# Index-step query residuals moved from the Vector engine to GpSimd, with their own completion semaphore

A Trainium2 kernel in raw Bass, reviewed for correctness before it was run.

## The reference

~~~python
import jax, jax.numpy as jnp
from jax import lax
import numpy as np
D_MODEL = 1024
BATCH = 1
SEQ = 1024
DEPTH = 2
DEC_BATCH = 1
DEC_SEQ = 64
PAST_LEN = 256
CHUNK = 64
MIX_W = D_MODEL
W_A = MIX_W // 2
W_B = MIX_W - W_A
HD_A = 64
N_HEADS_A = W_A // HD_A
N_KV_A = 2
N_IDX = 4
IDX_DIM = 64
MAX_TOPK = 256
HD_B = 128
N_HEADS_B = W_B // HD_B
Q_BLOCK = 128
ROPE_THETA = 10000.0
EPS = 1e-6
IDX_SCALE = (IDX_DIM ** -0.5) * (N_IDX ** -0.5)
IN_SIZES = (W_A, N_KV_A * HD_A, N_KV_A * HD_A, W_A,
            N_IDX * IDX_DIM, IDX_DIM, N_IDX,
            W_B, W_B, W_B, W_B)
IN_W = sum(IN_SIZES)
kernel_name = 'hymba_dsa_retention_stream_step'
def split_cols(p):
    out = []
    o = 0
    for n in IN_SIZES:
        out.append(p[..., o:o + n])
        o += n
    return out
def rms_norm(x, g):
    xf = x.astype(jnp.float32)
    y = xf * lax.rsqrt(jnp.mean(xf * xf, axis=-1, keepdims=True) + EPS)
    return (y * g.astype(jnp.float32)).astype(x.dtype)
def rope(x, pos):
    d = x.shape[-1]
    half = d // 2
    inv = ROPE_THETA ** (-jnp.arange(half, dtype=jnp.float32) * 2.0 / d)
    ang = pos.astype(jnp.float32)[:, None] * inv[None, :]
    cos = jnp.cos(ang)[None, :, None, :]
    sin = jnp.sin(ang)[None, :, None, :]
    xf = x.astype(jnp.float32)
    x1, x2 = xf[..., :half], xf[..., half:]
    return jnp.concatenate([x1 * cos - x2 * sin, x2 * cos + x1 * sin], axis=-1).astype(x.dtype)
def chunk_limit(pos):
    return (pos // CHUNK + 1) * CHUNK
def dsa_attention(q, qi, wi, pos, k, v, ki):
    B, T = q.shape[0], q.shape[1]
    S = k.shape[1]
    topk = min(MAX_TOPK, S // 4)
    qb = min(Q_BLOCK, T)
    nb = T // qb
    key_pos = jnp.arange(S, dtype=jnp.int32)
    def blocks(a):
        return jnp.moveaxis(a.reshape((B, nb, qb) + a.shape[2:]), 1, 0)
    def one_block(args):
        q_b, qi_b, wi_b, pos_b = args
        lim = chunk_limit(pos_b)
        rel = jax.nn.relu(jnp.einsum('bqhd,bsd->bqhs', qi_b, ki).astype(jnp.float32))
        score = jnp.einsum('bqhs,bqh->bqs', rel, wi_b.astype(jnp.float32)) * IDX_SCALE
        score = jnp.where(key_pos[None, None, :] < lim[None, :, None], score, -jnp.inf)
        _, idx = lax.top_k(score, topk)
        valid = idx < lim[None, :, None]
        kg = jax.vmap(lambda a, i: a[i])(k, idx)
        vg = jax.vmap(lambda a, i: a[i])(v, idx)
        qg = q_b.reshape(B, qb, N_KV_A, N_HEADS_A // N_KV_A, HD_A)
        logits = jnp.einsum('bqngd,bqknd->bqngk', qg, kg).astype(jnp.float32) * (HD_A ** -0.5)
        logits = jnp.where(valid[:, :, None, None, :], logits, -jnp.inf)
        p = jax.nn.softmax(logits, axis=-1).astype(v.dtype)
        o = jnp.einsum('bqngk,bqknd->bqngd', p, vg)
        return o.reshape(B, qb, N_HEADS_A * HD_A)
    out = lax.map(one_block, (blocks(q), blocks(qi), blocks(wi), pos.reshape(nb, qb)))
    return jnp.moveaxis(out, 0, 1).reshape(B, T, N_HEADS_A * HD_A)
def retention(q, k, v, s0):
    B, T, H, d = q.shape
    c = min(CHUNK, T)
    nc = T // c
    lg = jnp.log1p(-jnp.exp2(-5.0 - jnp.arange(H, dtype=jnp.float32)))
    i = jnp.arange(c, dtype=jnp.float32)
    diff = i[:, None] - i[None, :]
    dmask = jnp.exp(jnp.where(diff >= 0, diff[None] * lg[:, None, None], -jnp.inf))
    q_dec = jnp.exp((i + 1.0)[:, None] * lg[None, :])
    k_dec = jnp.exp((c - 1.0 - i)[:, None] * lg[None, :])
    s_dec = jnp.exp(c * lg)
    def step(s, blk):
        qc, kc, vc = blk
        att = jnp.einsum('bihd,bjhd->bhij', qc, kc) * dmask[None]
        o = (jnp.einsum('bhij,bjhe->bihe', att, vc)
             + jnp.einsum('bihd,bhde->bihe', qc, s) * q_dec[None, :, :, None])
        s = s * s_dec[None, :, None, None] + jnp.einsum('bjhd,bjhe->bhde', kc * k_dec[None, :, :, None], vc)
        return s, o
    def blocks(a):
        return jnp.moveaxis(a.astype(jnp.float32).reshape(B, nc, c, H, d), 1, 0)
    s, o = lax.scan(step, s0.astype(jnp.float32), (blocks(q), blocks(k), blocks(v)))
    return jnp.moveaxis(o, 0, 1).reshape(B, T, H, d), s
def head_group_norm(o):
    mu = jnp.mean(o, axis=-1, keepdims=True)
    var = jnp.mean(jnp.square(o - mu), axis=-1, keepdims=True)
    return (o - mu) * lax.rsqrt(var + EPS)
def trunk_layer(x, c, pos, w_ada, b_ada, g_pre, w_in, w_out, g_post, past):
    B, T, _ = x.shape
    mod = jax.nn.silu(c) @ w_ada + b_ada
    shift, scale, gate = jnp.split(mod, 3, axis=-1)
    h = rms_norm(x, g_pre) * (1.0 + scale[:, None, :]) + shift[:, None, :]
    q_a, k_a, v_a, gate_a, q_i, k_i, w_i, q_b, k_b, v_b, gate_b = split_cols(h @ w_in)
    q_a = rope(q_a.reshape(B, T, N_HEADS_A, HD_A), pos)
    k_a = rope(k_a.reshape(B, T, N_KV_A, HD_A), pos)
    v_a = v_a.reshape(B, T, N_KV_A, HD_A)
    q_i = rope(q_i.reshape(B, T, N_IDX, IDX_DIM), pos)
    k_i = rope(k_i.reshape(B, T, 1, IDX_DIM), pos)[:, :, 0]
    if past is None:
        k_all, v_all, ki_all = k_a, v_a, k_i
        s0 = jnp.zeros((B, N_HEADS_B, HD_B, HD_B), jnp.float32)
    else:
        k_all = jnp.concatenate([past[0], k_a], axis=1)
        v_all = jnp.concatenate([past[1], v_a], axis=1)
        ki_all = jnp.concatenate([past[2], k_i], axis=1)
        s0 = past[3]
    o_a = dsa_attention(q_a, q_i, w_i, pos, k_all, v_all, ki_all)
    q_b = rope(q_b.reshape(B, T, N_HEADS_B, HD_B), pos)
    k_b = rope(k_b.reshape(B, T, N_HEADS_B, HD_B), pos) * (HD_B ** -0.5)
    v_b = v_b.reshape(B, T, N_HEADS_B, HD_B)
    o_b, s_new = retention(q_b, k_b, v_b, s0)
    o_b = head_group_norm(o_b).reshape(B, T, W_B).astype(x.dtype)
    mixed = jnp.concatenate([o_a * jax.nn.silu(gate_a), o_b * jax.nn.silu(gate_b)], axis=-1)
    y = rms_norm(mixed @ w_out, g_post)
    x = x + gate[:, None, :] * y
    return x, (k_a, v_a, k_i, s_new.astype(x.dtype))
def setup_inputs(seed: int = 0) -> dict:
    key = jax.random.key(seed)
    ks = jax.random.split(key, 16)
    f32 = jnp.float32
    D = D_MODEL
    return {
        'x_prompt': jax.random.normal(ks[0], (BATCH, SEQ, D), f32),
        'x_sample': jax.random.normal(ks[1], (DEC_BATCH, DEC_SEQ, D), f32),
        'cache_k_a': jax.random.normal(ks[2], (DEPTH, DEC_BATCH, PAST_LEN, N_KV_A, HD_A), f32),
        'cache_v_a': jax.random.normal(ks[3], (DEPTH, DEC_BATCH, PAST_LEN, N_KV_A, HD_A), f32),
        'cache_kidx_a': jax.random.normal(ks[4], (DEPTH, DEC_BATCH, PAST_LEN, IDX_DIM), f32),
        'state_s_b': 0.5 * jax.random.normal(ks[5], (DEPTH, DEC_BATCH, N_HEADS_B, HD_B, HD_B), f32),
        'c_prompt': jax.random.normal(ks[6], (BATCH, D), f32),
        'c_sample': jax.random.normal(ks[7], (DEC_BATCH, D), f32),
        'w_ada': 0.5 * (D ** -0.5) * jax.random.normal(ks[8], (DEPTH, D, 3 * D), f32),
        'b_ada': 0.02 * jax.random.normal(ks[9], (DEPTH, 3 * D), f32),
        'g_pre': 1.0 + 0.05 * jax.random.normal(ks[10], (DEPTH, D), f32),
        'w_in': (D ** -0.5) * jax.random.normal(ks[11], (DEPTH, D, IN_W), f32),
        'w_out': (MIX_W ** -0.5) * jax.random.normal(ks[12], (DEPTH, MIX_W, D), f32),
        'g_post': 1.0 + 0.05 * jax.random.normal(ks[13], (DEPTH, D), f32),
    }
def reference(x_prompt, x_sample, cache_k_a, cache_v_a, cache_kidx_a, state_s_b,
              c_prompt, c_sample, w_ada, b_ada, g_pre, w_in, w_out, g_post):
    past_len = cache_k_a.shape[2]
    pos_p = jnp.arange(x_prompt.shape[1], dtype=jnp.int32)
    pos_s = past_len + jnp.arange(x_sample.shape[1], dtype=jnp.int32)
    hp, hs = x_prompt, x_sample
    kp, vp, kip, sp = [], [], [], []
    ksm, vsm, kism, ssm = [], [], [], []
    for l in range(DEPTH):
        hp, (k_n, v_n, ki_n, s_n) = trunk_layer(hp, c_prompt, pos_p, w_ada[l], b_ada[l], g_pre[l],
                                                w_in[l], w_out[l], g_post[l], None)
        kp.append(k_n); vp.append(v_n); kip.append(ki_n); sp.append(s_n)
        hs, (k_n, v_n, ki_n, s_n) = trunk_layer(hs, c_sample, pos_s, w_ada[l], b_ada[l], g_pre[l],
                                                w_in[l], w_out[l], g_post[l],
                                                (cache_k_a[l], cache_v_a[l], cache_kidx_a[l], state_s_b[l]))
        ksm.append(k_n); vsm.append(v_n); kism.append(ki_n); ssm.append(s_n)
    return (hp, hs,
            jnp.stack(kp), jnp.stack(vp), jnp.stack(kip), jnp.stack(sp),
            jnp.stack(ksm), jnp.stack(vsm), jnp.stack(kism), jnp.stack(ssm))
_drawn_inputs = setup_inputs
def setup_inputs(seed=0):
    import zlib
    import numpy as np
    out = dict(_drawn_inputs(seed))
    spreads = {}
    factors = {}
    for name, (base, spread) in spreads.items():
        noise = np.random.default_rng([zlib.crc32(name.encode()), seed]).standard_normal(out[name].shape)
        drawn = base * np.exp(spread * noise) if base else spread * noise
        out[name] = __import__('jax').numpy.asarray(drawn.astype(out[name].dtype))
    for name, factor in factors.items():
        out[name] = (out[name] * factor).astype(out[name].dtype)
    return out
~~~

## The kernel before

This version passed the check below.

Parts that the change does not touch are left out, as marked.

~~~python
from contextlib import ExitStack
import numpy as np
import concourse.bass as bass
from concourse import mybir
ALU = mybir.AluOpType
ACT = mybir.ActivationFunctionType
F32 = mybir.dt.float32
F32R = mybir.dt.float32r
BF16 = mybir.dt.bfloat16
I32 = mybir.dt.int32
P = 128
D = 1024
KT = D // P
DEPTH = 2
SEQ = 1024
DEC = 64
PAST = 256
PT_ = SEQ // P
NT = PT_ + 1
SAMPLE = PT_
CHUNK = 64
HD = 64
TURN_QUARTER = 2
QUARTERS = 4
NKV = 2
GROUP = 4
NHB = 4
TOPK = 256
TOPK_S = min(TOPK, (PAST + DEC) // 4)
EPS = 1e-6
ATT_SCALE = HD ** -0.5
IDX_SCALE = 64 ** -0.5 * 4 ** -0.5
BIG = 2.0 ** 100
LOWEST = -3e38
HUGE = 3.4e38
Q_A, K_A, V_A, G_A, Q_I, Q_B, G_END = 0, 512, 640, 768, 1280, 1604, 3652
KIND = ["idx"] + ["ret"] * NHB + ["gate"] + ["att"] * NKV + ["out"] * 2
WIDTH = [324] + [512] * 5 + [384] * 2 + [512] * 2
NCH = len(KIND)
STEPS = DEPTH * NCH * NT
RET0, GATE, ATT0, OUT0, OUT1 = 1, 5, 6, 8, 9
SAMPLE_KEYS = SEQ
KEY_BLOCKS = PT_ + PAST // P + 1
SAMPLE_BLOCK = KEY_BLOCKS - 1
NKEYS = KEY_BLOCKS * P
SEARCHED = list(range(2, NT))
NS = len(SEARCHED)
ON_ACT = [PT_ - 2, PT_ - 1]
ON_DVE = [t for t in SEARCHED if t not in ON_ACT]
COLUMN = {t: n for n, t in enumerate(ON_DVE + ON_ACT)}
ND, NA = len(ON_DVE), len(ON_ACT)
BITS = 32
COUNTS = BITS * ND
# ... lines 54 to 66 left out
ROPE = ordinals(("idx", "ret", "att"))
RET = ordinals(("ret",))
ATT = ordinals(("att",))
GATES = ordinals(("gate",))
HILO = ordinals(("idx", "att"))
ROPE_STEPS = sorted(ROPE)
RET_STEPS = sorted(RET)
HILO_STEPS = sorted(HILO)
ATT_STEPS = sorted(ATT)
# ... lines 76 to 86 left out
SCORE_COLS = score_offset(NT)
assert SCORE_COLS == NT * 512
XLAG = 2
RAW_TILES = [SAMPLE - 2, SAMPLE - 1, SAMPLE]
# ... lines 91 to 141 left out
EXP_SLOT, TURN_SLOT, VALUE_SLOT, COPY_SLOT, BACK_SLOT = 1, 3, 7, 8, 9
# ... lines 143 to 160 left out
FIRST_GROUPS = (0, 2, 1, 3)
ADA_FIRST = [(0, grp, k) for grp in FIRST_GROUPS for k in range(KT)]
ADA_GROUPS = [(0, 4), (0, 5)] + [(l, grp) for l in range(1, DEPTH) for grp in range(6)]
ADA_LATER = [(l, grp, k) for l, grp in ADA_GROUPS for k in range(KT)]
ADA_QUOTA = {**{t: 4 for t in range(3, NT)},
# ... lines 166 to 173 left out
EARLY_GROUPS = [ada_group(t) for t in range(NT) if ada_group(t) is not None]
# ... lines 175 to 190 left out
RAW = raw_items()
RAW_AT = {item: n for n, item in enumerate(RAW)}
# ... lines 193 to 220 left out
TURNS, LOGITS = plan_units()
TURN_AT = {key: n for n, key in enumerate(TURNS)}
IDX_TURN_AT = {("q", g): n for n, g in enumerate(k for k in range(STEPS) if kind(k) == "idx")}
ATT_LOGITS = [key for key in LOGITS if key[0] == "l" and kind(key[1]) == "att"]
LOGITS = [key for key in LOGITS if key not in set(ATT_LOGITS)]
LOGIT_AT = {key: n for n, key in enumerate(LOGITS)}
ATT_LOGIT_AT = {key: n for n, key in enumerate(ATT_LOGITS)}
PART_AT = {part: n for n, part in enumerate((g, p) for g in ATT_STEPS for p in range(len(att_parts(g))))}
RB = 2
RAWS = 3
RELUS = 4
ADA_SLOTS = 5
WS = 2 * KT - 2
LATE = 2 * KT - WS
ADAS = 8
QUOTAS = (4.75, 4.75)
# ... lines 237 to 261 left out
class Ring:
# ... lines 263 to 266 left out
    def bank(self, key):
        return self.banks[self.place(key)[0]]
    def wait_free(self, eng, key):
        slot, turn = self.place(key)
        if turn:
            eng.wait_ge(self.taken[slot], turn)
    def wait_full(self, eng, key):
        slot, turn = self.place(key)
        eng.wait_ge(self.full[slot], turn + 1)
    def wait_taken(self, eng, key):
        slot, turn = self.place(key)
        eng.wait_ge(self.taken[slot], turn + 1)
    def filled(self, ins, key):
        ins.then_inc(self.full[self.place(key)[0]], 1)
    def take(self, ins, key):
        ins.then_inc(self.taken[self.place(key)[0]], 1)
class Stores:
    def __init__(self, sem):
        self.sem, self.issued = sem, 0
    def add(self, dma):
        dma.then_inc(self.sem, 16)
        self.issued += 16
    def wait(self, eng):
        if self.issued:
            eng.wait_ge(self.sem, self.issued)
def build(nc, x_prompt, x_sample, cache_k_a, cache_v_a, cache_kidx_a, state_s_b, c_prompt, c_sample,
          w_ada, b_ada, g_pre, w_in, w_out, g_post,
# ... lines 294 to 296 left out
    with ExitStack() as ctx:
        def sb(name, shape, dt=F32):
            return ctx.enter_context(nc.sbuf_tensor(name, shape, dt))
        def sem(name):
            return ctx.enter_context(nc.semaphore(name))
        mixed_dram = nc.dram_tensor("mixed_dram", (NT, P, D), F32, kind="Internal").ap()
        gates_dram = nc.dram_tensor("gates_dram", (NT, P, 512), F32, kind="Internal").ap()
        x_dram = nc.dram_tensor("x_dram", (NT, P, D), F32, kind="Internal").ap()
# ... lines 305 to 315 left out
        U = sb("U", [P, 6016])
# ... lines 317 to 400 left out
        def bank(name):
            return ctx.enter_context(nc.psum_tensor(name, [P, 512], F32))
# ... lines 403 to 434 left out
        h_lo_ready = sem("h_lo_ready")
        mix_hi_ready = sem("mix_hi_ready")
        proj_done = sem("proj_done")
        proj_taken = sem("proj_taken")
        low_copied = sem("low_copied")
        sample_summed = sem("sample_summed")
        rope_done = sem("rope_done")
        index_weights_ready = sem("index_weights_ready")
        turn_full = [sem(f"turn_full{n}") for n in range(RB)]
        turn_taken = [sem(f"turn_taken{n}") for n in range(RB)]
        queries_high = sem("queries_high")
        queries_split = sem("queries_split")
        keys_high = sem("keys_high")
        keys_split = sem("keys_split")
        cache_high = sem("cache_high")
        cache_split = sem("cache_split")
        first_quarter = sem("first_quarter")
        idx_turned = sem("idx_turned")
        idx_turn_taken = sem("idx_turn_taken")
        logit_full = [sem(f"logit_full{n}") for n in range(RB)]
        logit_taken = [sem(f"logit_taken{n}") for n in range(RB)]
        att_full = [sem(f"att_full{n}") for n in range(3)]
        att_taken = [sem(f"att_taken{n}") for n in range(3)]
        relu_used = sem("relu_used")
        neg_ready = sem("neg_ready")
# ... lines 460 to 487 left out
        logits = Ring(logit_banks, LOGIT_AT, logit_full, logit_taken)
        att_logits = Ring([*logit_banks, spare], ATT_LOGIT_AT, att_full, att_taken)
        def turns_of(g):
            return idx_turns if kind(g) == "idx" else turns
        def ada_row(n):
            return ada_row_idx if n in EARLY_GROUPS else ada_row_ret
        def ring_of(g):
            return att_logits if kind(g) == "att" else logits
        def cache_ordinal(g):
            return sum(1 for k in range(g + 1) if has_cache_turn(k))
        def splits_before(g):
            return sum(1 for k in HILO if k < g)
        def hidden_half(l, t, u):
            return 2 * (l * NT + t) + u
        def tokens(t):
            return P if t < SAMPLE else DEC
        def x_slot(n):
            return n % 3
        def x_before(n):
            return [m for m in range(n) if x_slot(m) == x_slot(n)]
        def xt(n):
            return third_input if n < NT and x_slot(n) == 2 else xt_slots[x_slot(n)]
        def turned_raw(l, t):
            return l == 0 or t in RAW_TILES
        def diagonal_ordinal(l, t):
            return t if l == 0 else NT + (l - 1) * len(RAW_TILES) + RAW_TILES.index(t)
        def diagonal(l, t):
            return (late_diagonal if l else root_diagonal)[:, t % 2, :]
        def wait_x(eng, n):
            eng.wait_ge(x_landed[x_slot(n)], 16 * (len(x_before(n)) + 1))
        def xn(l, t):
            return xn_slots[t % xns(l)]
# ... lines 520 to 529 left out
        def out_ordinal(g):
            l = lct(g)[0]
            return 1 + (RET[g] + l * NKV * NT if g in RET else (l + 1) * NHB * NT + ATT[g])
        def keys_stored_before(g):
            return 16 * sum(1 for k in HILO if k < g and ROPE[k] % 2 == ROPE[g] % 2)
        def x_ordinal(l, t):
            return (l + 1) * NT + t
        def wait_keys_free(eng, g):
            n = HILO[g]
            last_use = n - n % NT - 2 if n % NT < SAMPLE else n - NT
            for m in {n - 2, last_use}:
                if m >= 0:
                    j = HILO_STEPS[m]
                    t = lct(j)[2]
                    if kind(j) == "att" or t in SEARCHED:
                        held = valid_keys(t) if kind(j) == "idx" else blocks_of(t)[1] * P
                        ring_of(j).wait_full(eng, ("l", j, 3, len(key_parts(held)) - 1))
        def wait_cache_free(eng, g):
            if HILO[g] >= NT:
                j = HILO_STEPS[HILO[g] - NT + 1]
                n = valid_keys(SAMPLE) if kind(j) == "idx" else blocks_of(SAMPLE)[1] * P
                ring_of(j).wait_full(eng, ("l", j, 3, len(key_parts(n)) - 1))
        def raw_value(n):
            return 16 * sum(2 if RAW[m][0] == "w" and KIND[RAW[m][1] // KT % NCH] == "att" else 1
# ... lines 554 to 556 left out
        def _(sp):
# ... lines 558 to 624 left out
            for i in range(-1, STEPS + 2):
# ... lines 626 to 694 left out
                if kind(i - 1) == "att":
# ... lines 696 to 702 left out
                    else:
                        sp.wait_ge(masks_done, l * NS + SEARCHED.index(6) + 1)
                    a = 256 * (c - ATT0)
                    sp.dma_start(gate_in[:, n % 2, :], gates_dram[t, :, a:a + 256]).then_inc(gate_landed[n % 2], 16)
# ... lines 707 to 744 left out
        def _(pe):
# ... lines 746 to 759 left out
            def project(g, quarter):
                C = g // NT
# ... lines 762 to 785 left out
            def dot_keys(i, q):
# ... lines 787 to 800 left out
                for h, p in heads:
                    a, m = parts[p]
                    key = ("l", g, h, p)
                    out, both_halves = ring.bank(key)[:, 0:m], queries[:, HILO[g] % 2, h, :]
                    nc.tensor.matmul(out, both_halves, keys_hi[:, k0 + a:k0 + a + m], start=True, stop=False)
                    ring.filled(nc.tensor.matmul(out, both_halves, keys_lo[:, k0 + a:k0 + a + m],
# ... lines 807 to 814 left out
            def weigh_values(g):
# ... lines 816 to 820 left out
                for p, (a, m) in enumerate(att_parts(g)):
# ... lines 822 to 824 left out
                    for b in range(m // P):
                        kb = a // P + b
                        v = values[:, c - ATT0, first + kb, :]
                        for pair in (0, 1):
                            ins = nc.tensor.matmul(out_bank[HD * pair:HD * pair + HD, 0:256], v,
                                                   probsT[part + pair][:, :, b * P:(b + 1) * P],
                                                   start=(kb == 0), stop=(kb == nblk - 1))
                    ins.then_inc(pv_done, 1)
            def turn_back(g):
                pe.wait_ge(out_taken, out_ordinal(g) + 1)
                turn(("o", g), [out_T[:, b * P:(b + 1) * P] for b in (0, 1)])
            def middle(g, q):
                t = lct(g)[2]
                if q == 0 and (kind(g) == "idx" and t in SEARCHED or kind(g) == "att"):
                    pe.wait_ge(queries_split, HILO[g] + 1)
                    pe.wait_ge(keys_split, HILO[g] + 1)
                    if t == SAMPLE:
                        pe.wait_ge(cache_split, cache_ordinal(g))
                values_first = q == QUARTERS - 1
                if att_head(g + 1, q, TURN_SLOT) is not None and not values_first:
                    turn_probs(att_head(g + 1, q, TURN_SLOT), False)
                if dots_at(g + 1, q):
                    dot_keys(g + 1, q)
                if kind(g) == "ret" and q == 1:
                    turns.wait_taken(pe, ("q", g))
                    qk = qkT[:, RET[g] % 3, :]
                    logits.wait_free(pe, ("att", g))
# ... lines 852 to 967 left out
        def _(act):
# ... lines 969 to 986 left out
            squared = []
            def square(src, total, signal, value, dump):
                if squared:
                    act.wait_ge(*squared[-1])
                nc.scalar.activation(dump, src, ACT.Square, scale=D ** -0.5, accum_out=total).then_inc(signal, 1)
                squared.append((signal, value))
            def split_weights(s):
                n = RAW_AT[("w", s)]
                C = s // KT
# ... lines 996 to 1009 left out
            def take_projection(g):
                l, c, t = lct(g)
                act.wait_ge(proj_done, g + 1)
                src = proj[g % 2]
                if kind(g - 1) == "idx" and kind(g) == "ret":
                    act.wait_ge(proj_taken, g)
                if t == SAMPLE:
                    w = WIDTH[c]
                    if g // NT:
                        act.wait_ge(sample_summed, g // NT)
                    act.wait_ge(rope_done, sum(1 for k in ROPE if k < g))
                    if splits_before(g):
                        act.wait_ge(queries_split, splits_before(g))
                        act.wait_ge(keys_split, splits_before(g))
                    nc.scalar.activation(sample_low[:, 0:w], src[DEC:P, 0:w], ACT.Copy).then_inc(low_copied, 1)
                    act.wait_ge(sample_summed, g // NT + 1)
                if kind(g) in ("idx", "ret", "att"):
                    ro = ROPE[g]
                    if ro >= 4:
                        act.wait_ge(rope_done, ro - 3)
                        if ROPE_STEPS[ro - 4] in RET:
                            act.wait_ge(out_full, RET[ROPE_STEPS[ro - 4]] + 1)
                    dst = rows[:, ro % 4, :]
                if kind(g) == "idx":
                    if l and t == 1:
                        act.wait_ge(x_squared, 2 * NT * (l + 1))
                    if HILO[g] >= 4 and relus_through(g - 4):
                        act.wait_ge(relu_used, relus_through(g - 4))
                    nc.scalar.activation(w_idx[:, t % 4, :], src[:, 320:324], ACT.Copy,
# ... lines 1039 to 1048 left out
                elif kind(g) == "gate":
                    n = GATES[g]
                    before = sum(1 for k in GATES if k < g and lct(k)[2] % 2 == t % 2)
                    if before:
                        act.wait_ge(gate_stored[t % 2], 16 * before)
# ... lines 1054 to 1058 left out
                else:
                    half = c - OUT0
                    if half == 0:
                        dst = y0[:, t, :]
                        if t == 0:
                            act.wait_ge(neg_ready, (ATT[g - 3] + 1) * GROUP)
                    else:
                        dst = y1[t % 2]
                        if t >= 2:
                            act.wait_ge(x_new, l * NT + t - 1)
                    if g == STEPS - 1:
                        square(src[:], squares[:, t, 0, half:half + 1], last_squared, 1, square_dump)
                        nc.scalar.activation(dst, src[:], ACT.Copy).then_inc(proj_taken, 1)
                    else:
                        nc.scalar.activation(dst, src[:], ACT.Copy)
                        square(src[:], squares[:, t, 0, half:half + 1], proj_taken, g + 1, square_dump)
            def square_x(n):
                t = n % NT
# ... lines 1077 to 1080 left out
            def take_turn(g):
# ... lines 1082 to 1084 left out
                if kind(g) == "ret":
                    r = RET[g]
                    if r >= 3:
                        act.wait_ge(out_full, r - 2)
                    turns.take(nc.scalar.activation(qkT[:, r % 3, :], src[:, 0:256], ACT.Copy), ("q", g))
                    t = lct(g)[2]
                    which, h = 3 if t == SAMPLE else 2, lct(g)[1] - RET0
                    if r >= 2:
                        logits.wait_full(act, ("kv", RET_STEPS[r - 2]))
                    nc.scalar.activation(k_dec[:, r % 2, :], turned[:, ROPE[g] % 2, P:2 * P], ACT.Copy,
                                         scale=cols[:, which, h:h + 1]).then_inc(k_dec_ready, 1)
                    return
                n = HILO[g]
                if n:
                    act.wait_ge(queries_split, n)
                    act.wait_ge(keys_split, n)
                ring.take(nc.scalar.activation(raw_turn, src[:, 0:384], ACT.Copy), ("q", g))
                ring.wait_taken(act, ("q", g))
                wait_keys_free(act, g)
                for half in (0, 1):
                    at = slice(HD * half, HD * half + HD)
                    ins = nc.scalar.activation(queries[at, n % 2, half::2, :],
                                               raw_turn[at, 0:256].rearrange("p (h n) -> p h n", n=P), ACT.Copy)
                ins.then_inc(queries_high, 1)
            def take_cache(g):
                turns.wait_full(act, ("cache", g))
                turns.take(nc.scalar.activation(cache_turn, turns.bank(("cache", g))[:, 0:PAST], ACT.Copy),
# ... lines 1112 to 1122 left out
            def copy_out(g):
                act.wait_ge(pv_done, PART_AT[g, len(att_parts(g)) - 1] + 1)
                if ATT[g]:
                    turns.wait_full(act, ("o", ATT_STEPS[ATT[g] - 1]))
                nc.scalar.activation(out_T[:], out_bank[:, 0:256], ACT.Copy).then_inc(out_taken, 1)
            def middle(g, q):
# ... lines 1129 to 1144 left out
                if n is not None:
# ... lines 1146 to 1148 left out
                    if ATT[g] >= 3 and h == 0:
                        act.wait_ge(att_ready, ATT[g] - 2)
                    nc.scalar.activation(probs[n % 4][:, 0:w], probs[n % 4][:, 0:w], ACT.Exp,
                                         bias=neg_max[:, n % 4:n % 4 + 1], scale=ATT_SCALE,
                                         accum_out=row_sum[:, ATT[g] % 3, h:h + 1]).then_inc(probs_ready, 1)
            def test_bit(g):
                l, b = lct(g)[0], tested_bit(g)
                for t in ON_ACT:
# ... lines 1157 to 1159 left out
                    else:
                        act.wait_ge(scored, l * NA + ON_ACT.index(t) + 1)
                        act.wait_ge(relu_used, relu_count[0])
                    if n >= 2:
# ... lines 1164 to 1204 left out
            for i in range(-1, STEPS + 2):
# ... lines 1206 to 1268 left out
                if 4 <= i + 5 < NT:
                    t = i + 5
                    wait_x(act, t)
                    square_x(t)
        @block.gpsimd
        def _(pool):
            def lower_weights(s):
                C = s // KT
                w = WIDTH[C % NCH]
                n = RAW_AT[("w", s)]
                pool.wait_ge(w_hi_ready, s + 1)
                nc.gpsimd.tensor_tensor(w_lo[:, s % WS, 0:w], w_raw[:, n % RAWS, 0:w],
                                        w_hi[:, s % WS, 0:w].bitcast(F32), ALU.subtract).then_inc(w_lo_ready, 1)
            def lower_hidden(l, t):
                for u in (0, 1):
                    pool.wait_ge(h_hi_ready, hidden_half(l, t, u) + 1)
                    nc.gpsimd.tensor_tensor(low_half(t, u), by_slice(xn(l, t)[:, u * 512:(u + 1) * 512], t),
                                            high_half(t, u).bitcast(F32), ALU.subtract).then_inc(h_lo_ready, 1)
            def split_keys(g):
                n, t = HILO[g], lct(g)[2]
                blk = t if t < SAMPLE else SAMPLE_BLOCK
                at = slice(blk * P, (blk + 1) * P)
                turns_of(g).wait_taken(pool, ("q", g))
                wait_keys_free(pool, g)
                nc.gpsimd.tensor_copy(keys_hi[:, at], raw_turn[:, 256:384]).then_inc(keys_high, 1)
                pool.wait_ge(keys_high, n + 1)
                nc.gpsimd.tensor_tensor(keys_lo[:, at], raw_turn[:, 256:384], keys_hi[:, at].bitcast(F32),
                                        ALU.subtract).then_inc(keys_split, 1)
            def split_cache(g):
                n = cache_ordinal(g)
                at = slice(SAMPLE_KEYS, SAMPLE_KEYS + PAST)
                turns.wait_taken(pool, ("cache", g))
                wait_cache_free(pool, g)
                nc.gpsimd.tensor_copy(keys_hi[:, at], cache_turn).then_inc(cache_high, 1)
                pool.wait_ge(cache_high, n)
                nc.gpsimd.tensor_tensor(keys_lo[:, at], cache_turn, keys_hi[:, at].bitcast(F32),
                                        ALU.subtract).then_inc(cache_split, 1)
            roots = [0]
            ret_units = []
            def take_roots(lo, hi):
                n = roots[0]
                pool.wait_ge(means_ready, n + 1)
                nc.gpsimd.tensor_tensor(rstd[:, n % 2, lo:hi], means[:, n % 2, lo:hi],
                                        minus_half[:].to_broadcast([P, hi - lo]), ALU.pow).then_inc(rstd_ready, 1)
                roots[0] += 1
            def gate_retained(g):
                r = RET[g]
                a, b = r % 6 - 2, r % 9 - 2
                unit = ret_units.pop(0)
                pool.wait_ge(rstd_ready, unit + 1)
                for k in range(3):
                    ins = nc.gpsimd.tensor_scalar(o_raw[:, a + k, :], o_raw[:, a + k, :], mean_var[:, a + k, 0:1],
                                                  rstd[:, unit % 2, k:k + 1], ALU.subtract, ALU.mult)
                ins.then_inc(ret_normed, 1)
                pool.wait_ge(ret_normed, r // 3 + 1)
                nc.gpsimd.tensor_tensor(o_raw[:, a:a + 3, :], o_raw[:, a:a + 3, :], gate_b[:, b:b + 3, :],
                                        ALU.mult).then_inc(ret_out, 1)
            def input_diagonal(l, t):
                s, n = t % 2, diagonal_ordinal(l, t)
                pool.wait_ge(x_squared, 2 * (l * NT + t) + 2)
                q = squares[:, t + XLAG, 1, :]
                nc.gpsimd.tensor_scalar(input_mean[:, s, :], q[:, 0:1], q[:, 1:2], EPS, ALU.add,
                                        ALU.add).then_inc(input_summed, 1)
                pool.wait_ge(input_summed, n + 1)
                nc.gpsimd.tensor_tensor(input_root[:, s, :], input_mean[:, s, :], minus_half[:],
                                        ALU.pow).then_inc(input_rooted, 1)
                if t >= 2 and turned_raw(l, t - 2):
                    turns.wait_full(pool, ("h", l, t - 2, 1))
                pool.wait_ge(input_rooted, n + 1)
                nc.gpsimd.tensor_scalar(diagonal(l, t), ident[:], input_root[:, s, :], None,
                                        ALU.mult).then_inc(diagonal_ready, 1)
            nc.gpsimd.memset(silu_c, 0.0).then_inc(ada_zeroed, 1)
            def norm_x(l, t):
                n = l * NT + t
                pool.wait_ge(rstd_ready, roots[0])
                wait_x(pool, n)
                if t >= xns(l):
                    pool.wait_ge(h_lo_ready, hidden_half(l, t - xns(l), 1) + 1)
                else:
                    pool.wait_ge(value_stored, 16 * NKV * NT * l)
                nc.gpsimd.tensor_scalar(xn(l, t), xt(n), rstd[:, (roots[0] - 1) % 2, 1:2], None,
                                        ALU.mult).then_inc(xn_ready, 1)
            nc.gpsimd.memset(minus_half[:], -0.5).then_inc(consts_set, 1)
            pool.wait_ge(consts_set, 1)
            pool.wait_ge(rows_landed, 16 * (4 + 3 * DEPTH))
            input_diagonal(0, 0)
            for s in range(4):
# ... lines 1356 to 1361 left out
            for i in range(-1, STEPS + 2):
# ... lines 1363 to 1374 left out
                    input_diagonal(*raw_rows(i))
                if i < 0:
                    lower_hidden(0, 1)
                if early_slice(i + 1) is not None:
                    lower_weights(early_slice(i + 1))
                for s in late_slices(i + 1):
                    lower_weights(s)
                for l, t in hidden_turns(i - 1):
                    if l == 0 and i >= 0:
                        lower_hidden(l, t)
                if kind(i) in ("idx", "att"):
                    split_keys(i)
                if has_cache_turn(i):
                    split_cache(i)
                if roots_ret(i) is not None:
                    ret_units.append(roots[0])
                    take_roots(0, 3)
                if roots_ret(i - 1) is not None:
                    gate_retained(roots_ret(i - 1))
        @block.vector
        def _(dve):
            done = [0]
            last = [None]
            def do(ins):
                ins.then_inc(dve_done, 1)
                done[0] += 1
                last[0] = (dve_done, done[0])
                return done[0]
            def signal(ins, sem_, value):
                ins.then_inc(sem_, 1)
                last[0] = (sem_, value)
            def take(ring, ins, key):
                ring.take(ins, key)
                slot, turn = ring.place(key)
                last[0] = (ring.taken[slot], turn + 1)
            def fence():
                if last[0] is not None:
                    dve.wait_ge(*last[0])
            units = [0]
            def means_slot():
                return units[0] % 2
            def to_roots(ins):
                units[0] += 1
                signal(ins, means_ready, units[0])
                return units[0] - 1
            def mean_squares(t, lo, hi):
# ... lines 1421 to 1428 left out
            def rope(g):
                l, c, t = lct(g)
                ro = ROPE[g]
                heads, half = (2, 64) if kind(g) == "ret" else (5, 32)
                w = heads * 2 * half
                at = t if t < SAMPLE else PAST // P
                cs = cos_b[:, at, 0:64:64 // half].unsqueeze(1).to_broadcast([P, heads * 2, half])
                sn = sin_b[:, at, :, 0:64:64 // half].unsqueeze(1).to_broadcast([P, heads, 2, half])
                src = rows[:, ro % 4, 0:w]
                if kind(g) == "idx":
                    src = proj[g % 2][:, 0:w]
                    dve.wait_ge(index_weights_ready, l * NT + t + 1)
                else:
                    dve.wait_ge(proj_taken, g + 1)
                if splits_before(g):
                    dve.wait_ge(queries_split, splits_before(g))
                    dve.wait_ge(keys_split, splits_before(g))
                if ro:
                    dve.wait_ge(rope_done, ro)
                do(nc.vector.tensor_tensor(by_cos[:, 0:w].rearrange("p (h n) -> p h n", n=half),
                                           src.rearrange("p (h n) -> p h n", n=half), cs, ALU.mult))
                ins = nc.vector.tensor_tensor(by_sin[:, 0:w].rearrange("p (h s n) -> p h s n", s=2, n=half),
                                              src.rearrange("p (h s n) -> p h s n", s=2, n=half)[:, :, ::-1, :], sn,
                                              ALU.mult)
                if kind(g) == "idx":
                    signal(ins, proj_taken, g + 1)
                else:
                    do(ins)
# ... lines 1457 to 1461 left out
                if kind(g) != "ret":
                    do(nc.vector.tensor_tensor(turned[:, ro % 2, 320:384], by_cos[:, 256:320], by_sin[:, 256:320],
                                               ALU.add))
                signal(nc.vector.tensor_tensor(turned[:, ro % 2, 0:w], by_cos[:, 0:w], by_sin[:, 0:w], ALU.add),
                       rope_done, ro + 1)
            def lower_queries(g):
                n = HILO[g]
                dve.wait_ge(queries_high, n + 1)
                for half in (0, 1):
                    have, other = (slice(HD * h, HD * h + HD) for h in (half, 1 - half))
                    ins = nc.vector.tensor_tensor(queries[other, n % 2, half::2, :],
                                                  raw_turn[have, 0:256].rearrange("p (h n) -> p h n", n=P),
                                                  queries[have, n % 2, half::2, :].bitcast(F32), ALU.subtract)
                    if half == 0:
                        do(ins)
                signal(ins, queries_split, n + 1)
            def weigh_relus(g, q):
                t = lct(g)[2]
                dst = scores(t)
                parts = key_parts(valid_keys(t))
                for h, p in dots_at(g + 1, q):
                    a, m = parts[p]
                    w = w_idx[:, t % 4, h:h + 1]
                    n = relu_count[0]
                    logits.wait_taken(dve, ("l", g, h, p))
                    src, acc = relu[n % RELUS][:, 0:m], dst[:, a:a + m]
                    if h == 0:
                        fence()
                        ins = nc.vector.tensor_scalar(acc, src, w, None, ALU.mult)
                    else:
                        dve.wait_ge(relu_used, weighed[p])
                        ins = nc.vector.scalar_tensor_tensor(acc, src, w, acc, ALU.mult, ALU.add)
                    signal(ins, relu_used, n + 1)
                    weighed[p] = n + 1
                    relu_count[0] += 1
                    if h == 3 and p == len(parts) - 1 and t < SAMPLE:
                        fence()
                        ins = nc.vector.memset(dst[0:CHUNK, (t + 1) * P - CHUNK:(t + 1) * P], LOWEST)
                        if t in ON_ACT:
                            signal(ins, scored, lct(g)[0] * NA + ON_ACT.index(t) + 1)
                        else:
                            do(ins)
# ... lines 1504 to 1751 left out
            def modulate_half(u):
# ... lines 1753 to 1763 left out
                fence()
                signal(nc.vector.scalar_tensor_tensor(pre_scale[:, 0, k, :], pre_scale[:, 0, k, :], 1.0,
                                                      column(0, 1)[:, k, :].to_broadcast([P, 4, 2]),
                                                      ALU.add, ALU.mult), half_ready, u + 1)
# ... lines 1768 to 1774 left out
            for i in range(-1, STEPS + 2):
# ... lines 1776 to 1790 left out
                passes_here = list(search_range(lct(j)[0], j)) if kind(j) in ("ret", "gate") else []
                half = len(passes_here) // 2
                if 0 <= j < STEPS and tested_bit(j) is not None:
                    settle_bit(j)
                for q in range(QUARTERS):
                    if q == 0 and kind(i) in ("idx", "ret", "att"):
                        rope(i)
                    if q == 0:
                        for n in kept + passes_here[:half]:
                            count_pass(n)
                    if q == 0 and last_residual(i):
                        add_residual(lct(i)[0] - 1, SAMPLE, unit)
                    if i >= 0 and kind(i) == "idx" and q < 2:
                        for l, t in hidden_turns(i - 1):
                            take_hidden(l, t, (q,))
                    if q == TURN_QUARTER and kind(i) == "idx":
                        lower_queries(i)
                    if kind(j) == "idx":
                        weigh_relus(j, q)
                    if kind(j) == "ret" and q == 1:
                        retain(j)
                    if kind(j) == "att":
                        row_maxima(j, q)
                    if att_step(i, q, BACK_SLOT) is not None:
                        finish_attention(att_step(i, q, BACK_SLOT))
                    if q == 2 and kind(i - 2) == "ret":
                        measure_retained(i - 2)
                if kind(i) == "att":
                    lower_queries(i)
                if mixed_turn(i):
                    lower_mixed(*mixed_turn(i))
                if kind(i) == "idx":
                    take_group(i)
                behind = passes_here[half:]
                for n in behind[:1]:
                    count_pass(n)
# ... lines 1827 to 1845 left out
                if roots_first(i):
                    l, t, lo, hi = roots_first(i)
                    if not last_residual(i + 1):
                        add_residual(l, t, unit, (1,) if i + 1 == STEPS - 1 else (0, 1))
def rope_tables(half):
    inv = np.float32(10000.0) ** (-np.arange(half, dtype=np.float32) * np.float32(2.0) / np.float32(2 * half))
    ang = np.arange(SEQ, dtype=np.float32)[:, None] * inv.astype(np.float32)[None, :]
# ... lines 1853 to 1867 left out
INS = ["x_prompt", "x_sample", "cache_k_a", "cache_v_a", "cache_kidx_a", "state_s_b", "c_prompt", "c_sample",
       "w_ada", "b_ada", "g_pre", "w_in", "w_out", "g_post"]
OUTS = [(1, SEQ, D), (1, DEC, D),
        (DEPTH, 1, SEQ, NKV, HD), (DEPTH, 1, SEQ, NKV, HD), (DEPTH, 1, SEQ, HD), (DEPTH, 1, NHB, P, P),
        (DEPTH, 1, DEC, NKV, HD), (DEPTH, 1, DEC, NKV, HD), (DEPTH, 1, DEC, HD), (DEPTH, 1, NHB, P, P)]
def kernel(**inputs):
# ... lines 1874 to 1879 left out
    for name, a in [(n, np.ascontiguousarray(inputs[n])) for n in INS] + [(f"t{n}", a) for n, a in enumerate(consts)]:
        arrays[f"in_{name}_dram"] = a
        args.append(nc.dram_tensor(f"in_{name}_dram", a.shape, mybir.dt.from_np(a.dtype), kind="ExternalInput").ap())
    for i, shape in enumerate(OUTS):
        args.append(nc.dram_tensor(f"out_{i}_dram", shape, F32, kind="ExternalOutput").ap())
# ... lines 1885 to 1888 left out
~~~

## The change

The low halves of the index queries, `raw_turn` minus the rounded high half, were computed on the Vector engine in the middle of each index step. The change gives that work to GpSimd, directly after it splits the same step's keys, so the Vector engine is free for rope and relu weighing. Index steps now report on `index_split`, two increments per step, and attention steps keep `queries_split`. A helper, `wait_queries_split`, turns "the first n splits are done" into the right pair of waits for each consumer.

~~~diff
--- before.py
+++ after.py
@@ -443,8 +443,9 @@
         turn_full = [sem(f"turn_full{n}") for n in range(RB)]
         turn_taken = [sem(f"turn_taken{n}") for n in range(RB)]
         queries_high = sem("queries_high")
         queries_split = sem("queries_split")
+        index_split = sem("index_split")
         keys_high = sem("keys_high")
         keys_split = sem("keys_split")
         cache_high = sem("cache_high")
         cache_split = sem("cache_split")
@@ -496,8 +497,15 @@
         def cache_ordinal(g):
             return sum(1 for k in range(g + 1) if has_cache_turn(k))
         def splits_before(g):
             return sum(1 for k in HILO if k < g)
+        def wait_queries_split(eng, n):
+            last = [g for g in HILO_STEPS[:n]]
+            index = 2 * sum(1 for g in last if kind(g) == "idx")
+            if index:
+                eng.wait_ge(index_split, index)
+            if len(last) * 2 > index:
+                eng.wait_ge(queries_split, len(last) - index // 2)
         def hidden_half(l, t, u):
             return 2 * (l * NT + t) + u
         def tokens(t):
             return P if t < SAMPLE else DEC
@@ -835,9 +843,9 @@
                 turn(("o", g), [out_T[:, b * P:(b + 1) * P] for b in (0, 1)])
             def middle(g, q):
                 t = lct(g)[2]
                 if q == 0 and (kind(g) == "idx" and t in SEARCHED or kind(g) == "att"):
-                    pe.wait_ge(queries_split, HILO[g] + 1)
+                    wait_queries_split(pe, HILO[g] + 1)
                     pe.wait_ge(keys_split, HILO[g] + 1)
                     if t == SAMPLE:
                         pe.wait_ge(cache_split, cache_ordinal(g))
                 values_first = q == QUARTERS - 1
@@ -1018,9 +1026,9 @@
                     if g // NT:
                         act.wait_ge(sample_summed, g // NT)
                     act.wait_ge(rope_done, sum(1 for k in ROPE if k < g))
                     if splits_before(g):
-                        act.wait_ge(queries_split, splits_before(g))
+                        wait_queries_split(act, splits_before(g))
                         act.wait_ge(keys_split, splits_before(g))
                     nc.scalar.activation(sample_low[:, 0:w], src[DEC:P, 0:w], ACT.Copy).then_inc(low_copied, 1)
                     act.wait_ge(sample_summed, g // NT + 1)
                 if kind(g) in ("idx", "ret", "att"):
@@ -1095,9 +1103,9 @@
                                          scale=cols[:, which, h:h + 1]).then_inc(k_dec_ready, 1)
                     return
                 n = HILO[g]
                 if n:
-                    act.wait_ge(queries_split, n)
+                    wait_queries_split(act, n)
                     act.wait_ge(keys_split, n)
                 ring.take(nc.scalar.activation(raw_turn, src[:, 0:384], ACT.Copy), ("q", g))
                 ring.wait_taken(act, ("q", g))
                 wait_keys_free(act, g)
@@ -1293,8 +1301,17 @@
                 nc.gpsimd.tensor_copy(keys_hi[:, at], raw_turn[:, 256:384]).then_inc(keys_high, 1)
                 pool.wait_ge(keys_high, n + 1)
                 nc.gpsimd.tensor_tensor(keys_lo[:, at], raw_turn[:, 256:384], keys_hi[:, at].bitcast(F32),
                                         ALU.subtract).then_inc(keys_split, 1)
+            def lower_queries(g):
+                n = HILO[g]
+                pool.wait_ge(queries_high, n + 1)
+                for half in (0, 1):
+                    have, other = (slice(HD * h, HD * h + HD) for h in (half, 1 - half))
+                    nc.gpsimd.tensor_tensor(queries[other, n % 2, half::2, :],
+                                            raw_turn[have, 0:256].rearrange("p (h n) -> p h n", n=P),
+                                            queries[have, n % 2, half::2, :].bitcast(F32),
+                                            ALU.subtract).then_inc(index_split, 1)
             def split_cache(g):
                 n = cache_ordinal(g)
                 at = slice(SAMPLE_KEYS, SAMPLE_KEYS + PAST)
                 turns.wait_taken(pool, ("cache", g))
@@ -1383,8 +1400,10 @@
                     if l == 0 and i >= 0:
                         lower_hidden(l, t)
                 if kind(i) in ("idx", "att"):
                     split_keys(i)
+                if kind(i) == "idx":
+                    lower_queries(i)
                 if has_cache_turn(i):
                     split_cache(i)
                 if roots_ret(i) is not None:
                     ret_units.append(roots[0])
@@ -1440,9 +1459,9 @@
                     dve.wait_ge(index_weights_ready, l * NT + t + 1)
                 else:
                     dve.wait_ge(proj_taken, g + 1)
                 if splits_before(g):
-                    dve.wait_ge(queries_split, splits_before(g))
+                    wait_queries_split(dve, splits_before(g))
                     dve.wait_ge(keys_split, splits_before(g))
                 if ro:
                     dve.wait_ge(rope_done, ro)
                 do(nc.vector.tensor_tensor(by_cos[:, 0:w].rearrange("p (h n) -> p h n", n=half),
@@ -1473,9 +1492,9 @@
                                                   raw_turn[have, 0:256].rearrange("p (h n) -> p h n", n=P),
                                                   queries[have, n % 2, half::2, :].bitcast(F32), ALU.subtract)
                     if half == 0:
                         do(ins)
-                signal(ins, queries_split, n + 1)
+                signal(ins, queries_split, ATT[g] + 1)
             def weigh_relus(g, q):
                 t = lct(g)[2]
                 dst = scores(t)
                 parts = key_parts(valid_keys(t))
@@ -1802,10 +1821,8 @@
                         add_residual(lct(i)[0] - 1, SAMPLE, unit)
                     if i >= 0 and kind(i) == "idx" and q < 2:
                         for l, t in hidden_turns(i - 1):
                             take_hidden(l, t, (q,))
-                    if q == TURN_QUARTER and kind(i) == "idx":
-                        lower_queries(i)
                     if kind(j) == "idx":
                         weigh_relus(j, q)
                     if kind(j) == "ret" and q == 1:
                         retain(j)
~~~

## The check

The check is the build for the chip, then a run in the instruction-level simulator with its race detector on. The run must end, and the outputs must be finite and agree with the reference within bounds. The ways it can end:

A. it passes
B. a data race: two accesses to the same memory (SBUF, PSUM or DRAM) that nothing orders, a PSUM bank conflict among them
C. a semaphore race: a wait that different increments can meet, or an increment or clear that is not ordered with a wait and can change what the wait sees
D. deadlock or hang: instructions wait on each other for ever, whether the build finds the cycle, the simulator stops, or the run times out
E. NaN or inf turns up in an output or on the way
F. wrong values: finite, but they differ from the reference by more than the check allows
G. a read of memory that was never written or still holds another tile's data, or an access out of bounds
H. the build refuses the kernel: no space, an operand or instruction that the hardware rules do not allow, or a check of the builder such as low-precision accumulation
I. the chip stops the program with an error

## The review, before the run

**Counts.** The Pool `lower_queries` increments `index_split` once per half, so by 2 per index step. There are 9 index steps per layer, which gives 18 after layer 0 and 36 at the end. The Vector engine now calls its `lower_queries` only under `if kind(i) == "att":` and signals `ATT[g] + 1`, so `queries_split` runs 1 to 36.

`wait_queries_split(eng, n)` takes `HILO_STEPS[:n]`:
- n = 3 gives `index_split` ≥ 6 and no other wait.
- n = 9 gives 18 and no other wait.
- n = 10 gives 18 and `queries_split` ≥ 1.
- n = 27 gives 18 and 18.
- n = 28 (first index step of layer 1) gives 20 and 18.

All of these are reachable and exact. Each semaphore has one incrementing engine working in order, and every `index_split` wait is even, so it needs both halves.

**Readers and writers of `queries`.**
- ACT writes the high halves and increments `queries_high` on the second copy. Pool waits `queries_high, n + 1` before reading them.
- The two Pool instructions touch different data. Half 0 writes partitions 64–127 of heads 0 and 2. Half 1 reads partitions 64–127 of heads 1 and 3 and writes partitions 0–63 of those heads. Neither reads what the other wrote, so no Pool-to-Pool wait is needed.
- PE reads only after `wait_queries_split(pe, HILO[g] + 1)`.
- Reuse of parity n % 2 is guarded by `wait_keys_free`, called by ACT before its copies and by Pool in `split_keys` just before. It waits for the last logit of split n − 2.

**`raw_turn` and what shares its storage.** ACT overwrites it only after `wait_queries_split(act, n)` and `keys_split`. Rope and the `sample_low` copy wait on the same pair. `index_split` also implies ACT's copy through `queries_high`, so Vector rope stays ordered after ACT's write and reads.

**Deadlock.** Pool now blocks on `queries_high` for step i, but `split_keys(i)` immediately before it already waited for the raw copy of that step and for `wait_keys_free`. Between that copy and `queries_high`, ACT waits only on its own take and on the same `wait_keys_free`. Nothing there needs later Pool work such as `split_cache(i)`. The Vector engine's rope of step i+1 already waited on `keys_split` from the preceding Pool work. No new cycle appears.

**Lost implied ordering.** An index-step `queries_split` used to prove that the Vector engine had reached quarter 2. It now proves progress through `rope_done`, by way of PE's turn. The window holds `take_hidden`, the first relu weighings and, at the layer boundary, `add_residual`. Visible consumers have explicit signals: `relu_used`, `logits.wait_taken`, `h_hi_ready`, `x_new` and ring takes. The Vector engine's `fence()` follows `last[0]`, which stays valid.

**Operands.** Output and inputs are [64, 2, 128] views. The mix of fp32 and a bitcast high half matches `keys_lo` in `split_keys`, which Pool already computes. Both inputs start in the same quadrant and all operands are in SBUF. The subtraction is unchanged, so the low parts should match. Every byte read has been written by ACT.

**Least trusted place.** The Pool instruction reads partitions 0–63 and writes 64–127, or the reverse. No other visible Pool instruction shifts partitions. The Trainium skill's GPSIMD Engine Reference says each core handles its native 16 partitions in ordinary compute, which leaves a shifted output open to doubt. Starts of 0 and 64 with 64 partitions are quadrant-aligned, and the Vector engine used the same views, so a refusal looks unlikely.

The second doubt is a `queries_split` wait in an omitted section that still uses the old combined count. All visible waits were converted, and the omitted parts are said to be untouched. Such a wait could exceed 36 and hang. One extra semaphore is unlikely to exhaust the pool.

Chances: A 81%, B 5%, C 2%, D 4%, E 1%, F 2%, G 1%, H 3%, I 1%.

Forecast: A.

## The result

The version failed with a data race.

~~~text
RaceCondition: Serialization hazard (Pool instruction with Q7 core 4 writing SBUF partitions 64-79 then Pool instruction with Q7 core 0 writing SBUF partitions 64-79): the earlier instruction is Pool instruction #40 and engine Pool is only synchronized with Pool instructions through #39 when the current instruction issues; two Q7 cores both reading, or both writing, the same 16 SBUF partitions at the same time can corrupt data and hang the Pool engine (seen on trn2 hardware). Make the Pool engine wait for the earlier instruction's completion before it issues the current one.
Earlier instruction:
I-16735 :  PL TensorTensor wait:S[keys_high]>=1 out=[dt.float32r@keys_lo_set:[[1408, 128], [1, 128]]] in=[dt.float32@by_cos_sin_set+256:[[640, 128], [1, 128]], dt.float32@keys_hi_set:[[1408, 128], [1, 128]]] op=AluOpType.subtract  update:S[keys_split]++1
Current instruction:
I-16737 :  PL TensorTensor wait:S[queries_high]>=1 out=[dt.float32r@queries_set+65536:[[1024, 64], [256, 2], [1, 128]]] in=[dt.float32@by_cos_sin_set:[[640, 64], [1, 256]], dt.float32@queries_set:[[1024, 64], [256, 2], [1, 128]]] op=AluOpType.subtract  update:S[index_split]++1
~~~

## The repair

A later version passed the same check. Against the failing version:

~~~diff
--- before.py
+++ after.py
@@ -1298,25 +1298,28 @@
                 at = slice(blk * P, (blk + 1) * P)
                 turns_of(g).wait_taken(pool, ("q", g))
                 wait_keys_free(pool, g)
                 nc.gpsimd.tensor_copy(keys_hi[:, at], raw_turn[:, 256:384]).then_inc(keys_high, 1)
                 pool.wait_ge(keys_high, n + 1)
                 nc.gpsimd.tensor_tensor(keys_lo[:, at], raw_turn[:, 256:384], keys_hi[:, at].bitcast(F32),
                                         ALU.subtract).then_inc(keys_split, 1)
             def lower_queries(g):
                 n = HILO[g]
+                done = 2 * sum(1 for k in HILO if k < g and kind(k) == "idx")
                 pool.wait_ge(queries_high, n + 1)
+                pool.wait_ge(keys_split, n + 1)
                 for half in (0, 1):
                     have, other = (slice(HD * h, HD * h + HD) for h in (half, 1 - half))
                     nc.gpsimd.tensor_tensor(queries[other, n % 2, half::2, :],
                                             raw_turn[have, 0:256].rearrange("p (h n) -> p h n", n=P),
                                             queries[have, n % 2, half::2, :].bitcast(F32),
                                             ALU.subtract).then_inc(index_split, 1)
+                    pool.wait_ge(index_split, done + half + 1)
             def split_cache(g):
                 n = cache_ordinal(g)
                 at = slice(SAMPLE_KEYS, SAMPLE_KEYS + PAST)
                 turns.wait_taken(pool, ("cache", g))
                 wait_cache_free(pool, g)
                 nc.gpsimd.tensor_copy(keys_hi[:, at], cache_turn).then_inc(cache_high, 1)
                 pool.wait_ge(cache_high, n)
                 nc.gpsimd.tensor_tensor(keys_lo[:, at], cache_turn, keys_hi[:, at].bitcast(F32),
                                         ALU.subtract).then_inc(cache_split, 1)
~~~

## Which parts matter

Each of these was run through the same check:

- only the part of the repair at lines 1307 to 1308 (from `pool.wait_ge(queries_high, n + 1)`) of the failing version: failed with a data race ("RaceCondition: Serialization hazard (Pool instruction with Q7 core 0 reading SBUF partitions 64-79 then Pool instruction with Q7 core 4 reading SBUF partitions 64-79): the earlier instruction is Pool instruction #42 and engine Pool is only synchronized with Pool instructions through #40 when the current instruction issues; two Q7 cores both reading, or both writing, the same 16 SBUF partitions at the same time can corrupt data and hang the Pool engine (seen on trn2 hardware). Make the Pool engine wait for the earlier instruction's completion before it is")

## Why

**The fault.** The new Pool `lower_queries` reads one half of the partitions and writes the other. For `half` 0 its inputs are at `have` = partitions 0–63 and its output is at `other` = partitions 64–127. The printed current instruction is this half: its output is `queries_set+65536` with a row of 1024, and 65536 / 1024 = partition 64. The tool attributes the work on partitions 64–79 to Q7 core 0.

The instruction traced before it in the Pool stream is the end of `split_keys`, the subtraction into `keys_lo`. It covers all 128 partitions with no shift, so core 4 writes its partitions 64–79. Nothing in the failing version makes Pool wait for it.

**How the message arises.**
- Both printed waits have value 1, so n = 0. That is the first step in `HILO`, the index step g = 0.
- `pool.wait_ge(keys_high, n + 1)` waits for the copy into `keys_hi`. This fits "synchronized with Pool instructions through #39".
- Instruction #40 is the `keys_lo` subtraction. It increments `keys_split`, and Pool does not wait on that before `lower_queries`.
- `pool.wait_ge(queries_high, n + 1)` waits on ACT. ACT in turn waits for `keys_split` only up to n, and not at all when n is 0, so #40 is not implied.
- Core 0 may therefore write partitions 64–79 while core 4 is still writing them for #40.

The two instructions write different tensors, `queries_set` and `keys_lo_set`. The hazard is two cores writing into the same 16 partitions at once. It is not an overlap of bytes.

**The repair.** `pool.wait_ge(keys_split, n + 1)` makes Pool wait for #40 before the first shifted instruction. The part run shows this. With that line alone (lines 1307 to 1308), the tool reports Pool synchronized through #40 and the first hazard is gone.

That run still fails, on the other side of the pair. Instruction #42, with core 0 reading 64–79, is followed by a later instruction with core 4 reading 64–79. If #40 is the key subtraction and the halves follow it directly, #42 is `half` 1, which reads partitions 64–127.

`pool.wait_ge(index_split, done + half + 1)` closes this side. After `half` 1 it waits for `done` + 2, so both shifted instructions have completed before Pool issues anything else. `done` only supplies the value: twice the number of earlier index steps, because each step increments `index_split` twice.

Both waits are therefore needed in kind. One orders what comes before the shifted pair and the other orders what comes after. They are real completion waits, so they cure the hazard and do not just silence the check. `wait_queries_split` and the counts on `queries_split` are the same in the failing and the passing version.

**What is not settled.**
- The current instruction of the second run is not printed, so its line is unknown.
- The wait after `half` 0 may be unnecessary. The tool gives core 0 the partitions 64–79 in #40's successor and, on the reading above, again in #42, so both halves may use the same cores. A version with only the wait after `half` 1 was not run.
- The `index_split` wait without the `keys_split` wait was not run either. It comes after the first shifted instruction, so it cannot order #40 before it.

## On a chip

Harm on the chip is possible when the cores overlap: the tool message says two Q7 cores both reading, or both writing, the same 16 partitions "can corrupt data and hang the Pool engine (seen on trn2 hardware)". The Trainium skill's GPSIMD Engine Reference supports the overlap itself, since a core starts its next instruction once its own share of the last is done. No chip run of this kernel is shown.

## The review in hindsight

The review forecast A and gave B 5%. The step that failed is "Neither reads what the other wrote, so no Pool-to-Pool wait is needed." It compared only the two halves with each other, and only by bytes. Their neighbours in the Pool stream were never compared by core and partition.

The review did name the right place: "The Pool instruction reads partitions 0–63 and writes 64–127, or the reverse." It also recalled that each core handles its native 16 partitions. It then treated the doubt as a possible build refusal and closed it with "the Vector engine used the same views". That argument bears on a refusal, and no run showed one. It says nothing about the order of the cores, because Pool is eight cores that run apart and the Vector engine is not.

The code showed the missing wait before any run, though the rule against two cores writing the same partitions without shared bytes is stated by the tool message. The subtraction into `keys_lo` ends in `.then_inc(keys_split, 1)`, and the next Pool wait in `lower_queries` is `queries_high`, which ACT increments. ACT's own wait, `act.wait_ge(keys_split, n)`, is one short of covering it. The line `pool.wait_ge(keys_high, n + 1)` in `split_keys` already shows Pool waiting on its own work.

The semaphore counts and the deadlock argument were not contradicted by any run.

## What to carry to other kernels

When work moves from the Vector engine to GpSimd, compare the start partitions of every input and of the output. If they differ, some Q7 core may work on partitions that another core serves in the neighbouring instructions, even when no bytes overlap. Check that Pool waits for the completion of such earlier work before it issues the instruction, and for the instruction's own completion before a later Pool instruction in which another core serves those partitions. Here the wait in front alone still failed, and program order on Pool, or a wait on another engine that does not cover the last Pool instruction, does not count.
